# Transformer block with attention, gated linear attention, spatial gating and feed-forward

A Trainium2 kernel in Tile, and a series of changes to it. Each change is traced through the code, then its result is given.

The kernel normalises 256 rows of `x`, runs three branches on them, merges the gated branch outputs through `w_o`, and adds a feed-forward of four phases into the residual `h`. The products with `w_in`, the `w_br` weights, `w_o`, `w_ff1` and `w_ff2` use a high and a low float32r part; VectorE and ScalarE make the parts and TensorE accumulates three products per block in PSUM. The second half is a list of `Group` objects whose `pieces` are plain quads (`P`) or seven-product quads (`S`, pieces `A` and `B`), with weights fetched ahead into the three slots of `fraw`. After some groups, `g.last` queues transposes (`turns`), and these queue `block_sums` and then its `split`, one piece apart, through `todo`. `tc.manual_schedule(engines=ORDERED)` keeps TensorE, ScalarE, VectorE and SP in code order, and Tile supplies the semaphores and the slots.

## The inputs

The reference program's inputs, by name, type and shape:

~~~text
x: float32 [1, 256, 2048]
rpe_table: float32 [32, 4]
norm1_g: float32 [1, 2048]
w_in: float32 [1, 2048, 11792]
q_norm_g: float32 [1, 128]
k_norm_g: float32 [1, 128]
gla_lr_w: float32 [1, 16, 512]
gla_lr_b: float32 [1, 512]
gla_out_g: float32 [1, 256]
sg_ln_g: float32 [1, 512]
sg_ln_b: float32 [1, 512]
sg_w: float32 [1, 4, 128, 128]
sg_b: float32 [1, 4, 128]
w_br_a: float32 [1, 512, 2048]
w_br_b: float32 [1, 1024, 2048]
w_br_c: float32 [1, 512, 2048]
w_o: float32 [1, 2048, 2048]
norm2_g: float32 [1, 2048]
w_ff1: float32 [1, 2048, 8192]
w_ff2: float32 [1, 8192, 2048]
~~~

## The kernel

This version passes the check below.

~~~python
import math
from contextlib import ExitStack
import numpy as np
import concourse.bass as bass
import concourse.tile as tile
from concourse import mybir
from concourse._compat import with_exitstack
from concourse.masks import make_identity
F32 = mybir.dt.float32
F32R = mybir.dt.float32r
I32 = mybir.dt.int32
AF = mybir.ActivationFunctionType
ALU = mybir.AluOpType
AX = mybir.AxisListType
P = 128
T = 256
NT = 2
D = 2048
KT = D // P
HD = 128
NH = 4
DV = 256
CH = 64
LR = 16
FF = 4 * D
NB = 32
EPS = 1e-6
NEG = -1e30
GW = 512
KQ = 2
KL = 4
XC = 512
ORDERED = {mybir.EngineType.PE, mybir.EngineType.Activation, mybir.EngineType.DVE, mybir.EngineType.SP}
NT4 = 8
C_QA, C_KA, C_VA = 0, 512, 1024
C_QB, C_KB, C_VB, C_RB = 1536, 2048, 2560, 3584
C_LR = 4608
C_VC = 4624 + 512
C_GATE = 5648
PADS = (56, 24, 56)
ORDER = "P0 P1 P2 S3 P4 S5 S6 P7".split()
ORDER_F2 = "P0 P2 S1 S3 P4 S5 S6 P7".split()
ORDER_O = "P0 P1 P6 P7 S2 P4 S3 P5".split()
ORDER_G = "P0 P1 S2 S3 P4 S5 S6 P7".split()
def seven_of(order):
    return [int(c[1]) for c in order if c[0] == "S"]
def rpe_onehot():
    n = np.arange(T - 1, -1, -1)
    exact = NB // 2
    nf = np.maximum(n, 1).astype(np.float32)
    large = exact + (np.log(nf / exact) / math.log(128 / exact) * (NB - exact)).astype(np.int32)
    b = np.where(n < exact, n, np.minimum(large, NB - 1))
    return (np.arange(NB)[:, None] == b[None, :]).astype(np.float32)
@with_exitstack
def trunk(ctx: ExitStack, tc: tile.TileContext, x, rpe_table, norm1_g, w_in, q_norm_g, k_norm_g,
          gla_lr_w, gla_lr_b, gla_out_g, sg_ln_g, sg_ln_b, sg_w, sg_b, w_br_a, w_br_b, w_br_c,
          w_o, norm2_g, w_ff1, w_ff2, onehot, out):
    nc = tc.nc
    mm = nc.tensor.matmul
    cpool = ctx.enter_context(tc.tile_pool(name="cpool", bufs=1))
    acts = ctx.enter_context(tc.tile_pool(name="acts", bufs=1))
    gpool = ctx.enter_context(tc.tile_pool(name="gpool", bufs=1))
    cpool.tile([P, PADS[0]], F32, name="pad0")
    gpool.tile([P, PADS[1]], F32, name="pad1")
    rpad = ctx.enter_context(tc.tile_pool(name="rpad", bufs=1, side="right"))
    rpad.tile([P, PADS[2]], F32, name="pad2")
    w_ctx = tc.tile_pool(name="wpool", bufs=3, side="right")
    wpool = w_ctx.__enter__()
    early_ctx = tc.tile_pool(name="early", bufs=1)
    early = early_ctx.__enter__()
    psum = ctx.enter_context(tc.tile_pool(name="psum", bufs=8, space=bass.MemoryType.PSUM))
    dpool = ctx.enter_context(tc.tile_pool(name="dpool", bufs=1, space=bass.MemoryType.DRAM))
    def bank(name):
        return psum.tile([P, 512], F32, tag="ps", name=name)
    V_N2, V_Q, V_K, V_SB = 0, KT, KT + 1, KT + 2
    NV = V_SB + NH
    rows1 = early.tile([KT, P], F32, name="rows1")
    h = cpool.tile([P, NT, D], F32, name="h")
    ident = cpool.tile([P, P], F32, name="ident")
    make_identity(nc, ident)
    rows2 = early.tile([NV, P], F32, name="rows2")
    nc.gpsimd.dma_start(rows2[V_N2:V_N2 + KT, :], norm2_g.rearrange("o (k p) -> (o k) p", p=P))
    nc.gpsimd.dma_start(rows2[V_Q:V_Q + 1, :], q_norm_g)
    nc.gpsimd.dma_start(rows2[V_K:V_K + 1, :], k_norm_g)
    nc.gpsimd.dma_start(rows2[V_SB:V_SB + NH, :], sg_b[0])
    rpe = early.tile([NB, NH], F32, name="rpe")
    nc.gpsimd.dma_start(rpe, rpe_table)
    oneh = early.tile([NB, T], F32, name="oneh")
    nc.gpsimd.dma_start(oneh, onehot)
    lrwb = early.tile([LR + 1, 512], F32, name="lrwb")
    nc.gpsimd.dma_start(lrwb[:LR, :], gla_lr_w[0])
    nc.gpsimd.dma_start(lrwb[LR:LR + 1, :], gla_lr_b)
    og = early.tile([P, DV], F32, name="og")
    nc.gpsimd.dma_start(og, gla_out_g.to_broadcast([P, DV]))
    lng = early.tile([P, 512], F32, name="lng")
    nc.gpsimd.dma_start(lng, sg_ln_g.to_broadcast([P, 512]))
    lnb = early.tile([P, 512], F32, name="lnb")
    nc.gpsimd.dma_start(lnb, sg_ln_b.to_broadcast([P, 512]))
    sgw = early.tile([P, NH, P], F32, name="sgw")
    nc.gpsimd.dma_start(sgw, sg_w[0].rearrange("g t s -> t g s"))
    def tri(name, op, pat, cm):
        t = early.tile([P, P], F32, name=name)
        nc.gpsimd.memset(t, 1.0)
        nc.gpsimd.affine_select(out=t, in_=t, compare_op=op, fill=0.0, base=0,
                                pattern=[[pat, P]], channel_multiplier=cm)
        return t
    upper = tri("upper", ALU.is_ge, 1, -1)
    cum = tri("cum", ALU.is_ge, 1, -1)
    nc.gpsimd.memset(cum[0:CH, CH:P], 0.0)
    rest = tri("rest", ALU.is_gt, -1, 1)
    nc.gpsimd.memset(rest[CH:P, 0:CH], 0.0)
    cum_r = early.tile([P, P], F32R, name="cum_r")
    nc.gpsimd.tensor_copy(cum_r, cum)
    rest_r = early.tile([P, P], F32R, name="rest_r")
    nc.gpsimd.tensor_copy(rest_r, rest)
    cind = early.tile([P, 2], F32, name="cind")
    nc.gpsimd.memset(cind, 0.0)
    nc.gpsimd.memset(cind[0:CH, 0:1], 1.0)
    nc.gpsimd.memset(cind[CH:P, 1:2], 1.0)
    def v3(t, a):
        return t.rearrange("p (a b) -> p a b", a=a)
    pending = []
    def later(fn=None):
        pending.append(fn)
    def step():
        if pending:
            fn = pending.pop(0)
            if fn is not None:
                fn()
    def drain():
        while pending:
            step()
    def rsqrt(dst, a, shape):
        s = early.tile(shape, F32, tag=f"rs_s{shape[1]}", name="rs_s", bufs=2)
        nc.scalar.activation(s, a, AF.Sqrt)
        nc.vector.reciprocal(dst, s)
        t = early.tile(shape, F32, tag=f"rs_t{shape[1]}", name="rs_t", bufs=2)
        nc.vector.tensor_mul(t, dst, dst)
        nc.vector.tensor_mul(t, t, a)
        nc.vector.tensor_scalar(t, t, -0.5, 1.5, op0=ALU.mult, op1=ALU.add)
        nc.vector.tensor_mul(dst, dst, t)
    def split_ps(dst, ps, scale=None):
        hi, lo = dst[..., 0:T], dst[..., T:2 * T]
        if scale is None:
            nc.scalar.activation(hi, ps, AF.Copy)
            nc.vector.tensor_tensor(lo, ps, hi.bitcast(F32), ALU.subtract)
        else:
            n = scale.shape[1]
            for j in range(n):
                nc.scalar.activation(hi[:, j, :], ps[:, j, :], AF.Copy, scale=scale[:, j:j + 1])
            for j in range(n):
                nc.vector.scalar_tensor_tensor(lo[:, j, :], ps[:, j, :], scale[:, j:j + 1], hi[:, j, :].bitcast(F32),
                                               op0=ALU.mult, op1=ALU.subtract)
    def fetch(src, r0, c0, w, parts=1, half=None):
        raw = wpool.tile([P, KL, GW], F32, tag="wraw", name="wraw", bufs=3)
        per = KL // parts
        for j in range(0, KL, per):
            rj = r0 + j * P
            if half is not None and 2 * j == KL:
                half()
            nc.sync.dma_start(raw[:, j:j + per, :w],
                              src[rj:rj + per * P, c0:c0 + w].rearrange("(k p) c -> p k c", p=P))
        return raw
    def split_w(raw, j0, w, parts=1):
        hi = wpool.tile([P, KQ, GW], F32R, tag="whi", name="whi", bufs=3)
        lo = wpool.tile([P, KQ, GW], F32R, tag="wlo", name="wlo", bufs=3)
        per = KQ // parts
        for j in range(0, KQ, per):
            src = raw[:, j0 + j:j0 + j + per, :w]
            nc.scalar.activation(hi[:, j:j + per, :w], src, AF.Copy)
            nc.vector.tensor_tensor(lo[:, j:j + per, :w], src, hi[:, j:j + per, :w].bitcast(F32), ALU.subtract)
        return hi, lo
    def weights(src, r0, nk, c0, w):
        for l in range(0, nk, KL):
            raw = fetch(src, r0 + l * P, c0, w)
            for j in range(0, KL, KQ):
                yield split_w(raw, j, w)
    def products(ps, act, k0, q, nk, hi, lo, w):
        for tt in range(NT):
            for j in range(KQ):
                k = q * KQ + j
                xh = act[:, k0 + k, tt * P:(tt + 1) * P]
                xl = act[:, k0 + k, T + tt * P:T + (tt + 1) * P]
                mm(ps[tt][:, :w], xh, hi[:, j, :w], start=(k == 0), stop=False)
                mm(ps[tt][:, :w], xh, lo[:, j, :w], start=False, stop=False)
                mm(ps[tt][:, :w], xl, hi[:, j, :w], start=False, stop=(k == nk - 1))
    def group_a(src, r0, nk, c0, w, act, k0=0):
        ps = [bank(f"ga{tt}") for tt in range(NT)]
        for q, (hi, lo) in enumerate(weights(src, r0, nk, c0, w)):
            products(ps, act, k0, q, nk, hi, lo, w)
            step()
        return ps
    def transpose4(ps, srcs):
        for i, s in enumerate(srcs):
            nc.tensor.transpose(ps[:, i * P:(i + 1) * P], s, ident)
    def columns(rows, n, name):
        ps = bank("cols")
        nc.tensor.transpose(ps[:, :n], rows, ident[:n, :n])
        t = cpool.tile([P, n], F32, name=name)
        nc.vector.tensor_copy(t, ps[:, :n])
        return t
    g1 = []
    xT = acts.tile([P, KT, 2 * T], F32R, tag="act0", name="xT")
    yT = acts.tile([P, KT, 2 * T], F32R, tag="act1", name="yT")
    def xt_pair(kp):
        ps = bank("xt")
        transpose4(ps, [h[:, tt, (2 * kp + j) * P:(2 * kp + j + 1) * P] for j in range(2) for tt in range(NT)])
        split_ps(xT[:, 2 * kp:2 * kp + 2, :], v3(ps, 2), g1[0][:, 2 * kp:2 * kp + 2])
    def load_x(c0, c1):
        nc.sync.dma_start(h[:, :, c0:c1], x[0, :, c0:c1].rearrange("(t p) c -> p t c", p=P))
    rb = early.tile([NB, NH, P], F32, name="rb")
    def first_group(c0):
        with tc.manual_schedule(engines=ORDERED):
            ps = [bank(f"ga{tt}") for tt in range(NT)]
            wts = {}
            warm = early.tile([P, 1], F32, name="warm")
            nc.vector.memset(warm, 1.0)
            nc.scalar.activation(warm, warm, AF.Sqrt)
            load_x(0, 256)
            nc.sync.dma_start(rows1, norm1_g.rearrange("o (k p) -> (o k) p", p=P))
            g1.append(columns(rows1, KT, "g1"))
            for q in range(KT // KQ + 1):
                if q < KT // KQ:
                    if q == 0:
                        raw = fetch(w_in[0], 0, c0, 512, parts=KL, half=lambda: load_x(256, 512))
                    elif q % 2 == 0:
                        load_x(q * 256, q * 256 + 512)
                        raw = fetch(w_in[0], q * KQ * P, c0, 512, parts=2)
                    xt_pair(q)
                    wts[q] = split_w(raw, q % 2 * KQ, 512, parts=KQ)
                    if q >= 4:
                        squares(q - 4)
                if q:
                    products(ps, xT, 0, q - 1, KT, *wts.pop(q - 1), 512)
            stats()
            cols = columns(rows2, NV, "cols")
            nc.vector.tensor_copy(rb, rpe.rearrange("b (h o) -> b h o", o=1).to_broadcast([NB, NH, P]))
        return ps, cols
    br_ctx = tc.tile_pool(name="br", bufs=1)
    br = br_ctx.__enter__()
    def t4(name):
        return br.tile([P, 1024], F32, tag="t4", name=name, bufs=NT4)
    def mask4(m):
        return m.bitcast(I32).rearrange("p (o t) -> p o t", o=1).to_broadcast([P, NH, P])
    r = gpool.tile([P, NT], F32, name="r")
    rq = early.tile([P, NT], F32, name="rq")
    rh = early.tile([P, NT], F32, name="rh")
    ssq = early.tile([P, NT, D // XC], F32, name="ssq")
    def squares(c):
        for tt in range(NT):
            junk = early.tile([P, XC], F32, tag="junk", name="junk")
            nc.scalar.activation(junk, h[:, tt, c * XC:(c + 1) * XC], AF.Square, accum_out=ssq[:, tt, c:c + 1])
    def stats():
        a = early.tile([P, NT], F32, name="st_a")
        nc.vector.tensor_reduce(out=a, in_=ssq, axis=AX.X, op=ALU.add)
        nc.vector.tensor_scalar(a, a, 1.0 / D, EPS, op0=ALU.mult, op1=ALU.add)
        rsqrt(r, a, [P, NT])
        nc.vector.tensor_scalar(rq, r, HD ** -0.5, None, op0=ALU.mult)
        nc.vector.tensor_mul(rh, r, r)
        nc.vector.tensor_scalar(rh, rh, 1.0 / HD, None, op0=ALU.mult)
    bias = [br.tile([P, NH, (tt + 1) * P], F32, name=f"bias{tt}") for tt in range(NT)]
    BW = 3 * P
    def bias_rows():
        bdram = dpool.tile([P, NH, BW], F32, name="bdram")
        for hp in range(2):
            ps = bank("pbias")
            for j in range(2):
                mm(ps[:, j * T:(j + 1) * T], rb[:, 2 * hp + j, :], oneh, start=True, stop=True)
            brow = v3(t4("brow")[:, :2 * BW], 2)
            nc.vector.memset(brow[:, :, T:], NEG)
            nc.vector.tensor_copy(brow[:, :, :T], v3(ps, 2))
            nc.gpsimd.dma_start(bdram[:, 2 * hp:2 * hp + 2, :], brow)
        for tt in range(NT):
            nc.gpsimd.dma_start(bias[tt], bass.AP(tensor=bdram.tensor, offset=bdram.offset + T - 1 - tt * P,
                                                  ap=[[NH * BW - 1, P], [BW, NH], [1, (tt + 1) * P]]))
    qk = {}
    def qk_norm(which, pqk, vg):
        sq, s8 = t4("sq"), early.tile([P, NT * NH], F32, tag="s8", name="s8", bufs=2)
        for tt in range(NT):
            nc.scalar.activation(sq[:, tt * 512:(tt + 1) * 512], pqk[tt], AF.Square)
        nc.vector.tensor_reduce(out=s8, in_=v3(sq, NT * NH), axis=AX.X, op=ALU.add)
        for tt in range(NT):
            sl = s8[:, tt * NH:(tt + 1) * NH]
            nc.vector.tensor_scalar(sl, sl, rh[:, tt:tt + 1], EPS, op0=ALU.mult, op1=ALU.add)
        r8 = early.tile([P, NT * NH], F32, tag="r8", name="r8", bufs=2)
        rsqrt(r8, s8, [P, NT * NH])
        qn = t4("qn")
        for tt in range(NT):
            sl = r8[:, tt * NH:(tt + 1) * NH]
            nc.vector.tensor_scalar(sl, sl, r[:, tt:tt + 1], None, op0=ALU.mult)
            nc.vector.tensor_tensor(v3(qn[:, tt * 512:(tt + 1) * 512], NH), v3(pqk[tt], NH),
                                    sl.rearrange("p (h o) -> p h o", o=1).to_broadcast([P, NH, HD]), ALU.mult)
        qk[which] = dst = v3(t4(which), NH)
        def turn(tt):
            ps = bank("qkt")
            transpose4(ps, [qn[:, (tt * NH + hh) * P:(tt * NH + hh + 1) * P] for hh in range(NH)])
            nc.scalar.activation(dst[:, :, tt * P:(tt + 1) * P], v3(ps, NH), AF.Copy, scale=cols[:, vg:vg + 1])
        later()
        later(lambda: turn(0))
        later(lambda: turn(1))
    sc, pT = {}, {}
    def scores(qi):
        n = (qi + 1) * P
        sc[qi] = s = br.tile([P, NH, n], F32, name=f"sc{qi}") if qi == 0 else v3(t4("sc1"), NH)
        per = 512 // n
        for b in range(NH // per):
            ps = bank("psc")
            for j in range(per):
                hh = b * per + j
                mm(ps[:, j * n:(j + 1) * n], qk["qT"][:, hh, qi * P:(qi + 1) * P], qk["kT"][:, hh, 0:n],
                   start=True, stop=True)
            nc.vector.scalar_tensor_tensor(s[:, b * per:(b + 1) * per, :], v3(ps, per), HD ** -0.5,
                                           bias[qi][:, b * per:(b + 1) * per, :], op0=ALU.mult, op1=ALU.add)
        nm = early.tile([P, NH], F32, tag="nm", name="nm", bufs=2)
        nc.vector.tensor_reduce(out=nm, in_=s, axis=AX.X, op=ALU.max, negate=True)
        sm = early.tile([P, NH], F32, tag="sm", name="sm", bufs=2)
        for hh in range(NH):
            nc.scalar.activation(s[:, hh, :], s[:, hh, :], AF.Exp, bias=nm[:, hh:hh + 1], accum_out=sm[:, hh:hh + 1])
        nc.vector.reciprocal(sm, sm)
        for hh in range(NH):
            nc.vector.tensor_scalar(s[:, hh, :], s[:, hh, :], sm[:, hh:hh + 1], None, op0=ALU.mult)
    def probs_t(qi, si):
        if si not in pT:
            pT[si] = v3(t4("pT0"), NH) if si == 0 else br.tile([P, NH, P], F32, name="pT1")
        ps = bank("ppt")
        transpose4(ps, [sc[qi][:, hh, si * P:(si + 1) * P] for hh in range(NH)])
        t0 = (qi - si) * P
        nc.scalar.activation(pT[si][:, :, t0:t0 + P], v3(ps, NH), AF.Copy)
    def attend(hp, va):
        ps = bank("pya")
        for j in range(2):
            hh = 2 * hp + j
            o = ps[:, j * T:(j + 1) * T]
            mm(o, va[:, 0, hh * P:(hh + 1) * P], pT[0][:, hh, :], start=True, stop=False, skip_group_check=True)
            mm(o[:, P:T], va[:, 1, hh * P:(hh + 1) * P], pT[1][:, hh, :], start=False, stop=True,
               skip_group_check=True)
        split_ps(yT[:, 2 * hp:2 * hp + 2, :], v3(ps, 2))
    pqa, cols = first_group(C_QA)
    qk_norm("qT", pqa, V_Q)
    pka = group_a(w_in[0], 0, KT, C_KA, 512, xT)
    qk_norm("kT", pka, V_K)
    later(bias_rows)
    pva = group_a(w_in[0], 0, KT, C_VA, 512, xT)
    va = v3(t4("va"), NT)
    for tt in range(NT):
        nc.scalar.activation(va[:, tt, :], pva[tt], AF.Copy, scale=r[:, tt:tt + 1])
    lrs = early.tile([P, NT, LR], F32, name="lrs")
    lrT = early.tile([LR + 1, T], F32, name="lrT")
    nc.vector.memset(lrT, 1.0)
    dec = early.tile([P, NT, NH, 2], F32, name="dec")
    G16 = 1.0 / 16.0
    dk = {}
    def lr_turn():
        ps = bank("lrt")
        for tt in range(NT):
            nc.tensor.transpose(ps[:LR, tt * P:(tt + 1) * P], lrs[:, tt, :], ident)
        nc.vector.tensor_copy(lrT[:LR, :], ps[:LR, :T])
    def log_sig():
        dk["la"] = la = v3(t4("la"), NT)
        pz = [bank("pz") for tt in range(NT)]
        sp = v3(t4("sp"), NT)
        for tt in range(NT):
            mm(pz[tt], lrT[:, tt * P:(tt + 1) * P], lrwb, start=True, stop=True)
        for tt in range(NT):
            nc.scalar.activation(sp[:, tt, :], pz[tt], AF.Abs)
        nc.scalar.activation(sp, sp, AF.Exp, scale=-1.0)
        nc.scalar.activation(sp, sp, AF.Ln, bias=1.0)
        for tt in range(NT):
            nc.vector.scalar_tensor_tensor(la[:, tt, :], pz[tt], 0.0, sp[:, tt, :], op0=ALU.min, op1=ALU.subtract)
        for e in ("lah", "lal"):
            dk[e] = br.tile([P, NT, 512], F32R, tag="t4r", name=e, bufs=2)
        nc.scalar.activation(dk["lah"], la, AF.Copy)
        nc.vector.tensor_tensor(dk["lal"], la, dk["lah"].bitcast(F32), ALU.subtract)
        for e in ("e1", "e2", "e3"):
            dk[e] = v3(t4(e), NT)
    def decays(tt):
        la = dk["la"][:, tt, :]
        pb, pr = bank("pb"), bank("pr")
        for ps, tri_r in ((pb, cum_r), (pr, rest_r)):
            mm(ps, tri_r, dk["lah"][:, tt, :], start=True, stop=False)
            mm(ps, tri_r, dk["lal"][:, tt, :], start=False, stop=True)
        pd = bank("pd")
        for hh in range(NH):
            mm(pd[:, 2 * hh:2 * hh + 2], la[:, hh * P:(hh + 1) * P], cind, start=True, stop=True)
        nc.scalar.activation(dk["e1"][:, tt, :], pb, AF.Exp, scale=G16)
        nc.scalar.activation(dk["e2"][:, tt, :], pb, AF.Exp, scale=-G16)
        nc.scalar.activation(dk["e3"][:, tt, :], pr, AF.Exp, scale=G16)
        nc.scalar.activation(dec[:, tt, :, :].rearrange("p h c -> p (h c)"), pd[:, :2 * NH], AF.Exp, scale=G16)
    wT = early.tile([P, NH, P], F32, name="wT")
    nc.gpsimd.memset(wT, 0.0)
    def w_turn():
        ps = bank("pwt")
        transpose4(ps, [sgw[:, g, :] for g in range(NH)])
        nc.vector.copy_predicated(wT, mask4(upper), v3(ps, NH))
    def mix(tt):
        ps = bank("pmx")
        for g in range(NH):
            mm(ps[:, g * P:(g + 1) * P], wT[:, g, :], v[:, tt, g * P:(g + 1) * P], start=True, stop=True)
        for g in range(NH):
            nc.vector.scalar_tensor_tensor(u[:, tt, g * P:(g + 1) * P], ps[:, g * P:(g + 1) * P],
                                           cols[:, V_SB + g:V_SB + g + 1], u[:, tt, g * P:(g + 1) * P],
                                           op0=ALU.add, op1=ALU.mult)
    def mix_turn(gp):
        ps = bank("pyc")
        transpose4(ps, [u[:, tt, (2 * gp + j) * P:(2 * gp + j + 1) * P] for j in range(2) for tt in range(NT)])
        k = 3 * NH + 2 * gp
        split_ps(yT[:, k:k + 2, :], v3(ps, 2))
    later(lambda: scores(0))
    later(lambda: scores(1))
    u, v = v3(t4("u"), NT), v3(t4("v"), NT)
    cuts = (0, 348, 694, 2 * 512 + LR)
    ends = (0, LR, LR + 512, 2 * 512 + LR)
    for c0, c1 in zip(cuts, cuts[1:]):
        pc = group_a(w_in[0], 0, KT, C_LR + c0, c1 - c0, xT)
        for i in range(3):
            a, b = max(c0, ends[i]), min(c1, ends[i + 1])
            if a >= b:
                continue
            for tt in range(NT):
                src = pc[tt][:, a - c0:b - c0]
                if i == 0:
                    nc.vector.tensor_scalar(lrs[:, tt, a:b], src, r[:, tt:tt + 1], None, op0=ALU.mult)
                else:
                    nc.scalar.activation((u, v)[i - 1][:, tt, a - ends[i]:b - ends[i]], src, AF.Gelu_apprx_tanh,
                                         scale=r[:, tt:tt + 1])
        if c0 == 0:
            later(lambda: probs_t(0, 0))
            later(lr_turn)
            later(lambda: probs_t(1, 0))
            later(lambda: probs_t(1, 1))
            later(log_sig)
            later(w_turn)
        elif c1 < cuts[-1]:
            later(lambda: attend(0, va))
            later(lambda: decays(0))
            later(lambda: attend(1, va))
            later(lambda: decays(1))
    mv = early.tile([P, NT, 2], F32, name="mv")
    for tt in range(NT):
        bs = early.tile([P, 6], F32, tag="bs", name="bs", bufs=2)
        nc.vector.bn_stats(bs, v[:, tt, :])
        nc.vector.bn_aggr(mv[:, tt, :], bs)
    va2 = early.tile([P, NT], F32, name="va2")
    nc.vector.tensor_scalar(va2, mv[:, :, 1], EPS, None, op0=ALU.add)
    vr = early.tile([P, NT], F32, name="vr")
    rsqrt(vr, va2, [P, NT])
    for tt in range(NT):
        vt = v[:, tt, :]
        nc.vector.tensor_scalar(vt, vt, mv[:, tt, 0:1], vr[:, tt:tt + 1], op0=ALU.subtract, op1=ALU.mult)
        nc.vector.tensor_mul(vt, vt, lng)
        nc.vector.tensor_add(vt, vt, lnb)
    for _ in range(3):
        later()
    for tt in range(NT):
        later(lambda tt=tt: mix(tt))
    later()
    for gp in range(2):
        later(lambda gp=gp: mix_turn(gp))
    pq = group_a(w_in[0], 0, KT, C_QB, 512, xT)
    qd, ki, ke = dk["e1"], dk["e2"], dk["e3"]
    for tt in range(NT):
        nc.vector.scalar_tensor_tensor(qd[:, tt, :], pq[tt], rq[:, tt:tt + 1], qd[:, tt, :], op0=ALU.mult, op1=ALU.mult)
    qdT, kiT = v3(t4("qdT"), NH), v3(t4("kiT"), NH)
    def qd_turn(src, dst, tt):
        ps = bank("qkt")
        transpose4(ps, [src[:, tt, hh * P:(hh + 1) * P] for hh in range(NH)])
        nc.scalar.activation(dst[:, :, tt * P:(tt + 1) * P], v3(ps, NH), AF.Copy)
    later(lambda: qd_turn(qd, qdT, 0))
    later(lambda: qd_turn(qd, qdT, 1))
    pk = group_a(w_in[0], 0, KT, C_KB, 512, xT)
    for tt in range(NT):
        nc.vector.scalar_tensor_tensor(ki[:, tt, :], pk[tt], r[:, tt:tt + 1], ki[:, tt, :], op0=ALU.mult, op1=ALU.mult)
        nc.vector.scalar_tensor_tensor(ke[:, tt, :], pk[tt], r[:, tt:tt + 1], ke[:, tt, :], op0=ALU.mult, op1=ALU.mult)
    later(lambda: qd_turn(ki, kiT, 0))
    later(lambda: qd_turn(ki, kiT, 1))
    amt = t4("am")
    nc.gpsimd.memset(amt, 0.0)
    def intra(tt):
        ps = bank("pam")
        for hh in range(NH):
            mm(ps[:, hh * P:(hh + 1) * P], kiT[:, hh, tt * P:(tt + 1) * P], qdT[:, hh, tt * P:(tt + 1) * P],
               start=True, stop=True)
        nc.vector.copy_predicated(v3(amt[:, tt * 512:(tt + 1) * 512], NH), mask4(cum), v3(ps, NH))
    later(lambda: intra(0))
    later(lambda: intra(1))
    am = amt.rearrange("p (n h t) -> p n h t", n=NT, h=NH)
    vb, ob, gate, st = {}, {}, {}, {}
    def states(hp, c):
        if c == 0:
            st[hp, 0] = v3(t4("st01"), 2)
            st[hp, 2] = br.tile([P, 512], F32, tag="st2", name="st2", bufs=2)
        dst = st[hp, 2] if c == 2 else st[hp, 0][:, c, :]
        tt, r0 = c // 2, (c % 2) * CH
        ps = bank("pst")
        for j in range(2):
            hh = 2 * hp + j
            mm(ps[:, j * DV:(j + 1) * DV], ke[r0:r0 + CH, tt, hh * P:(hh + 1) * P],
               vb[hp][r0:r0 + CH, tt, j * DV:(j + 1) * DV], start=True, stop=True)
        if c == 0:
            nc.vector.tensor_copy(dst, ps)
        else:
            for j in range(2):
                nc.vector.scalar_tensor_tensor(dst[:, j * DV:(j + 1) * DV], st[hp, 0][:, c - 1, j * DV:(j + 1) * DV],
                                               dec[:, tt, 2 * hp + j, c % 2:c % 2 + 1], ps[:, j * DV:(j + 1) * DV],
                                               op0=ALU.mult, op1=ALU.add)
    osq = early.tile([P, 2, NT, 2], F32, name="osq")
    def outputs(hp, tt):
        if tt == 0:
            ob[hp] = v3(t4("ob"), NT)
        ps = bank("po")
        for j in range(2):
            hh = 2 * hp + j
            o = ps[:, j * DV:(j + 1) * DV]
            mm(o, am[:, tt, hh, :], vb[hp][:, tt, j * DV:(j + 1) * DV], start=True, stop=False, skip_group_check=True)
            for cc in range(2):
                c = 2 * tt + cc
                if c:
                    s = st[hp, 2] if c == 3 else st[hp, 0][:, c - 1, :]
                    mm(o[cc * CH:(cc + 1) * CH, :], qdT[:, hh, c * CH:(c + 1) * CH], s[:, j * DV:(j + 1) * DV],
                       start=False, stop=True, skip_group_check=True)
        nc.scalar.activation(ob[hp][:, tt, :], ps, AF.Copy)
        for j in range(2):
            junk = early.tile([P, XC], F32, tag="junk", name="junk")
            nc.scalar.activation(junk[:, :DV], ob[hp][:, tt, j * DV:(j + 1) * DV], AF.Square,
                                 accum_out=osq[:, hp, tt, j:j + 1])
    def out_norm(hp):
        o4 = osq[:, hp].rearrange("p t j -> p (t j)")
        nc.vector.tensor_scalar(o4, o4, 1.0 / DV, EPS, op0=ALU.mult, op1=ALU.add)
        r4 = early.tile([P, 2 * NT], F32, tag="r4", name="r4", bufs=2)
        rsqrt(r4, o4, [P, 2 * NT])
        for tt in range(NT):
            for j in range(2):
                o = ob[hp][:, tt, j * DV:(j + 1) * DV]
                nc.vector.scalar_tensor_tensor(o, o, r4[:, 2 * tt + j:2 * tt + j + 1],
                                               gate[hp][:, tt, j * DV:(j + 1) * DV], op0=ALU.mult, op1=ALU.mult)
    def out_turn(hp, i):
        ps = bank("ybt")
        transpose4(ps, [ob[hp][:, tt, (2 * i + j) * P:(2 * i + j + 1) * P] for j in range(2) for tt in range(NT)])
        k = NH + 4 * hp + 2 * i
        split_ps(yT[:, k:k + 2, :], v3(ps, 2))
    for hp in range(2):
        pvb = group_a(w_in[0], 0, KT, C_VB + hp * 512, 512, xT)
        vb[hp] = v3(t4("vb"), NT)
        for tt in range(NT):
            nc.scalar.activation(vb[hp][:, tt, :], pvb[tt], AF.Copy, scale=r[:, tt:tt + 1])
        for c in range(3):
            later(lambda hp=hp, c=c: states(hp, c))
        later()
        for tt in range(NT):
            later(lambda hp=hp, tt=tt: outputs(hp, tt))
        prb = group_a(w_in[0], 0, KT, C_RB + hp * 512, 512, xT)
        gate[hp] = v3(t4("gate"), NT)
        for tt in range(NT):
            gv = gate[hp][:, tt, :]
            nc.scalar.activation(gv, prb[tt], AF.Sigmoid, scale=r[:, tt:tt + 1])
            nc.vector.scalar_tensor_tensor(gv, prb[tt], r[:, tt:tt + 1], gv, op0=ALU.mult, op1=ALU.mult)
            for j in range(2):
                nc.vector.tensor_mul(gv[:, j * DV:(j + 1) * DV], gv[:, j * DV:(j + 1) * DV], og)
        later(lambda hp=hp: out_norm(hp))
        later()
        for i in range(2):
            later(lambda hp=hp, i=i: out_turn(hp, i))
    pg = [group_a(w_in[0], 0, KT, C_GATE, 512, xT)]
    drain()
    br_ctx.__exit__(None, None, None)
    early_ctx.__exit__(None, None, None)
    ffp = ctx.enter_context(tc.tile_pool(name="ffp", bufs=1, reuse_waits="tile"))
    hsq = gpool.tile([P, NT, 4], F32, name="hsq")
    r2 = gpool.tile([P, NT], F32, name="r2")
    hs = gpool.tile([P, NT], F32, name="hs")
    def kinds_of(pairs, tag, bufs, per):
        out = {}
        for i in range(0, len(pairs), per):
            t = ffp.tile([P, per, 2, 4, P], F32R, tag=tag, name="kinds", bufs=bufs)
            out.update({kp: t[:, j] for j, kp in enumerate(pairs[i:i + per])})
        return out
    def block_sums(a, s):
        b = a.rearrange("p j (t c) -> p (j t) c", c=P)
        nc.vector.tensor_sub(b[:, 3], b[:, 1], b[:, 3])
        nc.vector.tensor_sub(b[:, 1], b[:, 0], b[:, 1])
        nc.vector.tensor_sub(b[:, 0], b[:, 3], b[:, 0])
        nc.vector.tensor_add(b[:, 2], b[:, 2], b[:, 0])
        def split():
            nc.scalar.activation(s[:, 0], b, AF.Copy)
            nc.vector.tensor_tensor(s[:, 1], b, s[:, 0].bitcast(F32), ALU.subtract)
        return split
    def both(fns):
        def go():
            rest = [r for r in [f() for f in fns] if r]
            return both(rest) if rest else None
        return go if fns else None
    def turn_into(dst, ks, srcs, gain=None, kinds={}, fn=AF.Copy):
        banks, halves, rest = [], [], []
        for s in srcs:
            banks.append(bank("tt"))
            transpose4(banks[-1], s)
        for k, ps in zip(ks, banks):
            a = ffp.tile([P, 2, T], F32, tag="half", name="half", bufs=3)
            halves.append(a)
            if gain is None:
                nc.scalar.activation(a, v3(ps, 2), fn)
            else:
                for j in range(2):
                    nc.scalar.activation(a[:, j, :], v3(ps, 2)[:, j, :], fn, scale=gain[:, k + j:k + j + 1])
        for k, a in zip(ks, halves):
            if dst is not None:
                split_ps(dst[:, k:k + 2, :], a)
            if k // 2 in kinds:
                rest.append(lambda a=a, s=kinds[k // 2]: block_sums(a, s))
        return both(rest)
    W2 = 2 * GW
    class Group:
        def __init__(self, src, r0, c0, act, sums, order, first, last, k0=0):
            self.src, self.r0, self.c0, self.act, self.sums, self.order = src, r0, c0, act, sums, order
            self.k0 = k0
            self.first, self.last = first, last
            self.banks, self.done = {}, {}
            z = sum(c[0] == "S" for c in order)
            p = len(order) - z
            self.total = dict(c11=6 * p + 3 * z, c12=6 * p + 3 * z, c21=6 * p + 3 * z, c22=6 * p,
                              P1=3 * z, P5=3 * z, P6=3 * z, P7=3 * z)
        def three(self, role, ah, al, wh, wl):
            if role not in self.banks:
                self.banks[role], self.done[role] = bank(role), 0
            for a, w in ((ah, wh), (ah, wl), (al, wh)):
                n = self.done[role]
                mm(self.banks[role], a, w, start=(n == 0), stop=(n == self.total[role] - 1))
                self.done[role] = n + 1
    def block(g, kp, tt, j):
        k, a = g.k0 + 2 * kp + j, made[g.act] if isinstance(g.act, str) else g.act
        return a[:, k, tt * P:(tt + 1) * P], a[:, k, T + tt * P:T + (tt + 1) * P]
    def kind(g, kp, i):
        return g.sums[kp][:, 0, i, :], g.sums[kp][:, 1, i, :]
    def fetch2(g, kp):
        raw = ffp.tile([P, 2, W2], F32, tag="fraw", name="fraw", bufs=3)
        nc.sync.dma_start(raw, g.src[g.r0 + 2 * kp * P:g.r0 + (2 * kp + 2) * P, g.c0:g.c0 + W2]
                          .rearrange("(k p) c -> p k c", p=P))
        return raw.rearrange("p k (c w) -> p (k c) w", c=2)
    slot = [0]
    def parts():
        i = slot[0] = (slot[0] + 1) % 3
        return (hlp.tile([P, 4, GW], F32R, tag=f"fhi{i}", name="fhi"),
                hlp.tile([P, 4, GW], F32R, tag=f"flo{i}", name="flo"))
    def split2(hi, lo, a, b, src, step=4):
        for i in range(a, b, step):
            e = min(b, i + step)
            nc.scalar.activation(hi[:, i:e], src[:, i - a:e - a], AF.Copy)
            nc.vector.tensor_tensor(lo[:, i:e], src[:, i - a:e - a], hi[:, i:e].bitcast(F32), ALU.subtract)
    def weight_sums(q, raws):
        raw = raws[q]
        ts = ffp.tile([P, 4, GW], F32, tag="fsum", name="fsum")
        raws[q] = raw, ts
        nc.vector.tensor_tensor(ts[:, 0:2], raw[:, 1:3], raw[:, 0:1].to_broadcast([P, 2, GW]), ALU.add)
        nc.vector.tensor_add(ts[:, 2], ts[:, 0], raw[:, 2])
        nc.vector.tensor_add(ts[:, 3], ts[:, 2], raw[:, 3])
    def prep(piece, raws):
        g, what, kp, q = piece
        raw = raws[q]
        hi, lo = parts()
        if what == "P":
            split2(hi, lo, 0, 4, raw, 2 if q == 0 else 4)
        elif what == "A":
            split2(hi, lo, 0, 3, raw[0][:, 1:4])
        else:
            raw, ts = raws.pop(q)
            split2(hi, lo, 0, 4, ts, 2)
        return hi, lo
    def multiply(piece, w, half=None):
        g, what, kp, q = piece
        hi, lo = w
        if what == "P":
            for tt in range(NT):
                for j in range(2):
                    for c in range(2):
                        g.three(f"c{tt + 1}{2 - c}", *block(g, kp, tt, j), hi[:, 2 * j + c], lo[:, 2 * j + c])
                if tt == 0 and half is not None:
                    half()
        else:
            if what == "A":
                todo = (("P1", block(g, kp, 0, 0)), ("c12", kind(g, kp, 2)), ("c11", block(g, kp, 0, 1)))
            else:
                todo = (("P5", kind(g, kp, 3)), ("P7", kind(g, kp, 1)), ("P6", kind(g, kp, 0)),
                        ("c21", block(g, kp, 1, 1)))
            for i, (role, a) in enumerate(todo):
                g.three(role, *a, hi[:, i], lo[:, i])
    def new_u():
        return ffp.tile([P, 4, GW], F32, tag="fu", name="fu", bufs=3)
    def seven(g):
        b = g.banks
        u = new_u()
        nc.scalar.activation(u[:, 1], b["P1"], AF.Copy)
        nc.vector.tensor_add(u[:, 0], u[:, 1], b["P6"])
        nc.vector.tensor_add(u[:, 3], u[:, 0], b["P7"])
        nc.vector.tensor_sub(u[:, 0], b["P5"], u[:, 0])
        nc.vector.tensor_sub(u[:, 2], b["P5"], u[:, 3])
        return u
    def turns(dst, n, c, src, gain, kinds, fn):
        return turn_into(dst, [n * 8 + c * 4 + 2 * jp for jp in range(2)],
                  [[src(tt, (c * 4 + 2 * jp + j) * P) for j in range(2) for tt in range(NT)] for jp in range(2)],
                  gain, kinds, fn)
    def residual(n):
        def into(tt, c, src):
            hv = h[:, tt, n * W2 + c * GW:n * W2 + (c + 1) * GW]
            nc.vector.tensor_add(hv, src, hv)
        def first(g):
            u = seven(g)
            for tt, c in ((0, 1), (1, 1), (0, 0), (1, 0)):
                into(tt, c, u[:, 2 * tt + c])
        def squares_of(c):
            for tt in range(NT):
                u = ffp.tile([P, 2, T], F32, tag="half", name="half", bufs=3).rearrange("p j t -> p (j t)")
                hv = h[:, tt, n * W2 + c * GW:n * W2 + (c + 1) * GW]
                nc.scalar.activation(u, hv, AF.Square, accum_out=hsq[:, tt, 2 * n + c:2 * n + c + 1])
        def last(g):
            for c in (1, 0):
                for tt in range(NT):
                    into(tt, c, g.banks[f"c{tt + 1}{2 - c}"])
            def src(tt, c0):
                return h[:, tt, n * W2 + c0:n * W2 + c0 + P]
            def norm():
                squares_of(1)
                squares_of(0)
                if n:
                    nc.vector.tensor_reduce(out=hs, in_=hsq, axis=AX.X, op=ALU.add)
                    nc.vector.tensor_scalar(hs, hs, 1.0 / D, EPS, op0=ALU.mult, op1=ALU.add)
                    return root
                return None
            def root():
                nc.scalar.activation(r2, hs, AF.Sqrt)
                nc.vector.reciprocal(r2, r2)
                t = gpool.tile([P, NT], F32, name="rt")
                nc.vector.tensor_mul(t, r2, r2)
                nc.vector.tensor_mul(t, t, hs)
                nc.vector.tensor_scalar(t, t, -0.5, 1.5, op0=ALU.mult, op1=ALU.add)
                nc.vector.tensor_mul(r2, r2, t)
            return [None, lambda: turns(made["hT"], n, 1, src, n2c, hS, AF.Copy),
                    lambda: turns(made["hT"], n, 0, src, n2c, hS, AF.Copy), norm]
        return first, last
    def square_in(ph, n):
        def first(g):
            g.u = seven(g)
        def last(g):
            b, u = g.banks, g.u
            if not fS:
                fS.update(kinds_of(seven_of(ORDER_F2), "xs", 1, 4))
                made["fT"] = acts.tile([P, KT, 2 * T], F32R, tag="act1", name="fT")
            for i, name in ((1, "c11"), (3, "c21"), (0, "c12"), (2, "c22")):
                nc.vector.tensor_add(u[:, i], u[:, i], b[name])
            def relu(c):
                for tt in range(NT):
                    nc.scalar.activation(u[:, 2 * tt + c], u[:, 2 * tt + c], AF.Relu,
                                         scale=r2[:, tt:tt + 1])
            def src(tt, c0):
                return u[:, 2 * tt + c0 // GW, c0 % GW:c0 % GW + P]
            return [lambda: (relu(1), relu(0)) and None, lambda: turns(made["fT"], n, 1, src, None, fS, AF.Square),
                    lambda: turns(made["fT"], n, 0, src, None, fS, AF.Square)]
        return first, last
    def add_in(ph, n):
        out_now = ph == FF // D - 1
        ends = out_now and n == 1
        def into(tt, c, src):
            hv = h[:, tt, n * W2 + c * GW:n * W2 + (c + 1) * GW]
            nc.vector.tensor_add(hv, src, hv)
            return hv
        def first(g):
            g.u = u = seven(g)
            if ends:
                for tt, c in ((0, 1), (1, 1), (0, 0), (1, 0)):
                    into(tt, c, u[:, 2 * tt + c])
        def last(g):
            for tt in range(NT):
                for c in range(2):
                    hv = into(tt, c, g.banks[f"c{tt + 1}{2 - c}"])
                    if ends:
                        c0 = n * W2 + c * GW
                        nc.sync.dma_start(out[0, tt * P:(tt + 1) * P, c0:c0 + GW], hv)
            if not ends:
                nc.gpsimd.dma_start(h[:, :, n * W2:(n + 1) * W2], g.u.rearrange("p (t c) w -> p t (c w)", t=NT),
                                    accum_op=ALU.add)
                if out_now:
                    nc.gpsimd.dma_start(out[0, :, n * W2:(n + 1) * W2].rearrange("(t p) c -> p t c", p=P),
                                        h[:, :, n * W2:(n + 1) * W2])
            return []
        return first, last
    def gate_in(i, hf):
        def first(g):
            g.u = seven(g)
        def last(g):
            b, u = g.banks, g.u
            gates[i, hf] = u
            for j, name in ((1, "c11"), (3, "c21"), (0, "c12"), (2, "c22")):
                nc.vector.tensor_add(u[:, j], u[:, j], b[name])
            def sigmoid():
                for tt in range(NT):
                    v = u[:, 2 * tt:2 * tt + 2]
                    nc.scalar.activation(v, v, AF.Sigmoid, scale=r[:, tt:tt + 1])
            if (i, hf) == (2, 1):
                mS.update(kinds_of(seven_of(ORDER_O), "xs", 1, 4))
                return [sigmoid, lambda: merged_turn(0, 1, gates[0, 0])]
            return [sigmoid]
        return first, last
    def merged_turn(n, c, m):
        def src(tt, c0):
            return m[:, 2 * tt + c0 // GW, c0 % GW:c0 % GW + P]
        return turns(mT, n, c, src, None, mS, AF.Copy)
    def branch_in(i, hf):
        def last(g):
            u = gates[i, hf]
            for tt in range(NT):
                for c in (1, 0):
                    v = u[:, 2 * tt + c]
                    nc.vector.tensor_mul(v, g.banks[f"c{tt + 1}{2 - c}"], v)
            if i:
                m = gates[0, hf]
                nc.vector.tensor_add(m, m, u)
            if (i, hf) == (2, 1):
                hS.update(kinds_of(seven_of(ORDER), "fu", 3, 2))
                made["hT"] = acts.tile([P, KT, 2 * T], F32R, tag="act0", name="hT")
                return [None, lambda: merged_turn(1, 1, m), lambda: merged_turn(1, 0, m)]
            if (i, hf) == (1, 1):
                return [None, lambda: merged_turn(0, 0, gates[0, 0])]
            return []
        return lambda g: None, last
    gates, mS, hS, fS = {}, {}, {}, {}
    n2c = cols[:, V_N2:V_N2 + KT]
    mT = yT
    made = {}
    xS = kinds_of(seven_of(ORDER_G), "xs", 1, 4)
    groups = []
    for hf in range(2):
        for i, (wsrc, k0, nk) in enumerate(((w_br_a, 0, 4), (w_br_b, 4, 8), (w_br_c, 12, 4))):
            if (i, hf) != (0, 0):
                groups.append(Group(w_in[0], 0, C_GATE + i * D + hf * W2, xT, xS, ORDER_G, *gate_in(i, hf)))
            groups.append(Group(wsrc[0], 0, hf * W2, yT, {}, [f"P{j}" for j in range(nk // 2)], *branch_in(i, hf), k0))
    for n in range(2):
        groups.append(Group(w_o[0], 0, n * W2, mT, mS, ORDER_O, *residual(n)))
    for ph in range(FF // D):
        for n in range(2):
            groups.append(Group(w_ff1[0], 0, ph * D + n * W2, "hT", hS, ORDER, *square_in(ph, n)))
        for n in range(2):
            groups.append(Group(w_ff2[0], ph * D, n * W2, "fT", fS, ORDER_F2, *add_in(ph, n)))
    pieces, quads = [], []
    for g in groups:
        for c in g.order:
            kp = int(c[1])
            pieces += [(g, w, kp, len(quads)) for w in ("P" if c[0] == "P" else "AB")]
            quads.append((g, kp))
    raws, wts, after = {}, {}, []
    LEAD = 2
    def ready(i):
        if i < len(pieces):
            q = pieces[i][3]
            while len(fetched) < min(q + 3, len(quads)):
                raws[len(fetched)] = fetch2(*quads[len(fetched)])
                fetched.append(1)
            wts[i] = prep(pieces[i], raws)
            if i + 1 < len(pieces) and pieces[i + 1][1] == "A":
                weight_sums(pieces[i + 1][3], raws)
    def xs_turn(kp):
        srcs = [h[:, tt, (2 * kp + j) * P:(2 * kp + j + 1) * P] for j in range(2) for tt in range(NT)]
        return turn_into(None, [2 * kp], [srcs], g1[0], xS)
    todo = {}
    def run(i, when):
        for fn in todo.pop((i, when), ()):
            rest = fn and fn()
            if rest:
                todo.setdefault((i + 1, "early"), []).insert(0, rest)
    fetched = []
    with tc.manual_schedule(engines=ORDERED):
        u = gates[0, 0] = new_u()
        def first_sigmoid(c):
            for tt in range(NT):
                nc.scalar.activation(u[:, 2 * tt + c], pg[c][tt], AF.Sigmoid, scale=r[:, tt:tt + 1])
        first_sigmoid(0)
        ps = [bank(f"ga{tt}") for tt in range(NT)]
        pg.append(ps)
        src, ahead, rest = weights(w_in[0], 0, KT, C_GATE + 512, 512), [], []
        ahead.append(next(src))
        ahead.append(next(src))
        pairs = seven_of(ORDER_G)
        for q in range(KT // KQ):
            if q + 2 < KT // KQ:
                ahead.append(next(src))
            rest = [r for r in [f() for f in rest] if r]
            products(ps, xT, 0, q, KT, *ahead.pop(0), 512)
            if pairs:
                rest.append(xs_turn(pairs.pop(0)))
        w_ctx.__exit__(None, None, None)
        hlp = ctx.enter_context(tc.tile_pool(name="hlp", bufs=1, side="right", reuse_waits="tile"))
        for i in range(LEAD):
            ready(i)
        first_sigmoid(1)
        for i, piece in enumerate(pieces):
            g = piece[0]
            ends = i + 1 == len(pieces) or pieces[i + 1][0] is not g
            if ends:
                g.first(g)
            ready(i + LEAD)
            run(i, "early")
            multiply(piece, wts.pop(i), half=lambda: run(i, "half"))
            run(i, "half")
            run(i, "late")
            if ends:
                for (d, when), fn in zip(((1, "early"), (1, "late"), (2, "half"), (3, "early")), g.last(g)):
                    todo.setdefault((i + d, when), []).append(fn)
_INS = ['x', 'rpe_table', 'norm1_g', 'w_in', 'q_norm_g', 'k_norm_g', 'gla_lr_w', 'gla_lr_b', 'gla_out_g',
        'sg_ln_g', 'sg_ln_b', 'sg_w', 'sg_b', 'w_br_a', 'w_br_b', 'w_br_c', 'w_o', 'norm2_g', 'w_ff1', 'w_ff2']
def kernel(**inputs):
    import concourse.bacc as _bacc
    from concourse.bass_utils import run_bass_kernel_spmd as _run
    nc = _bacc.Bacc("TRN2", target_bir_lowering=False, num_devices=1)
    arrays, args = {}, []
    for name in _INS + ['onehot']:
        a = rpe_onehot() if name == 'onehot' else np.ascontiguousarray(inputs[name])
        arrays[f"in_{name}_dram"] = a
        args.append(nc.dram_tensor(f"in_{name}_dram", a.shape, mybir.dt.from_np(a.dtype), kind="ExternalInput").ap())
    args.append(nc.dram_tensor("out_0_dram", (1, T, D), F32, kind="ExternalOutput").ap())
    with tile.TileContext(nc) as tc:
        trunk(tc, *args)
    r = _run(nc, [arrays], core_ids=[0])
    return r.results[0]["out_0_dram"]
~~~

## The check

Each version is built for the chip and then run in the instruction-level simulator with its race detector on. The run must end, and the outputs must be finite and agree with the reference within bounds. A version can fail by a data race (a PSUM bank conflict among them), a semaphore race, a deadlock, NaN or inf, wrong values, a read of memory that it has not written, or a refusal by the build. The simulator fills memory that was never written with NaN and refuses most reads of bytes that still belong to an earlier tile. Tile gives a tile its slot at its first write; tiles of one tag take their slots in the order in which the code first writes them, while other ready work may be reordered; a deadlock over slots is found when the kernel is built.

## Change 1, to the kernel above

~~~diff
--- before.py
+++ after.py
@@ -838,7 +838,7 @@
         for n in range(2):
             groups.append(Group(w_ff1[0], 0, ph * D + n * W2, "hT", hS, ORDER, *square_in(ph, n)))
         for n in range(2):
-            groups.append(Group(w_ff2[0], ph * D, n * W2, "fT", fS, ORDER_F2, *add_in(ph, n)))
+            groups.append(Group(w_ff2[0], ph * D, n * W2, "fT", fS, ORDER, *add_in(ph, n)))
     pieces, quads = [], []
     for g in groups:
         for c in g.order:
~~~

The two `w_ff2` groups of every phase now walk their quads in `ORDER` instead of `ORDER_F2`, while `fS` is still built from `seven_of(ORDER_F2)`. Two things are to be checked: whether every `S` quad that `ORDER` gives these groups has its entry in `fS` filled before `kind` reads it, and whether each `fT` block is written before `multiply` reaches it in the new sequence.

`ORDER` has `S` quads 3, 5 and 6, and `fS` has the keys 1, 3, 5 and 6, so each lookup by `kind` finds an entry. Let i be the last piece of a `w_ff1` group. `turns` runs after piece i+1 and again inside i+2; `block_sums` follows one piece later and `split` one more. Pair 3 is filled during the second `w_ff1` group. In the first `w_ff2` group pair 6 is filled before piece i+3 and pair 5 before i+4, while S5 starts at i+7 and S6 at i+9. Pair 1 is filled and left unread.

`fT` pairs 0 to 3 are written during the second `w_ff1` group. Pairs 6 and 7 follow P0 (i+1), and pairs 4 and 5 are written inside P1 (i+2). `ORDER` reaches P4 at i+6 and P7 at i+11, so each read follows its write in code and Tile makes the matmul wait. Of tag `half`, one tile (pair 3 or 6) awaits its `split` while the next turn takes two, which fits `bufs=3`.

Verdict: it passes the check.

Result: the version passed the check.

## Change 2, on top of change 1

~~~diff
--- before.py
+++ after.py
@@ -39,7 +39,7 @@
 C_GATE = 5648
 PADS = (56, 24, 56)
 ORDER = "P0 P1 P2 S3 P4 S5 S6 P7".split()
-ORDER_F2 = "P0 P2 S1 S3 P4 S5 S6 P7".split()
+ORDER_F2 = "P0 P1 S2 S3 P4 S5 S6 P7".split()
 ORDER_O = "P0 P1 P6 P7 S2 P4 S3 P5".split()
 ORDER_G = "P0 P1 S2 S3 P4 S5 S6 P7".split()
 def seven_of(order):
@@ -742,7 +742,7 @@
         def last(g):
             b, u = g.banks, g.u
             if not fS:
-                fS.update(kinds_of(seven_of(ORDER_F2), "xs", 1, 4))
+                fS.update(kinds_of(seven_of(ORDER), "xs", 1, 4))
                 made["fT"] = acts.tile([P, KT, 2 * T], F32R, tag="act1", name="fT")
             for i, name in ((1, "c11"), (3, "c21"), (0, "c12"), (2, "c22")):
                 nc.vector.tensor_add(u[:, i], u[:, i], b[name])
@@ -756,8 +756,7 @@
                     lambda: turns(made["fT"], n, 0, src, None, fS, AF.Square)]
         return first, last
     def add_in(ph, n):
-        out_now = ph == FF // D - 1
-        ends = out_now and n == 1
+        ends = ph == FF // D - 1
         def into(tt, c, src):
             hv = h[:, tt, n * W2 + c * GW:n * W2 + (c + 1) * GW]
             nc.vector.tensor_add(hv, src, hv)
@@ -777,9 +776,6 @@
             if not ends:
                 nc.gpsimd.dma_start(h[:, :, n * W2:(n + 1) * W2], g.u.rearrange("p (t c) w -> p t (c w)", t=NT),
                                     accum_op=ALU.add)
-                if out_now:
-                    nc.gpsimd.dma_start(out[0, :, n * W2:(n + 1) * W2].rearrange("(t p) c -> p t c", p=P),
-                                        h[:, :, n * W2:(n + 1) * W2])
             return []
         return first, last
     def gate_in(i, hf):
~~~

`fS` is now built from `ORDER`, `ORDER_F2` is redefined, and in the last phase both `add_in` groups add into `h` directly and store from `nc.sync`. Two things are to be checked: whether both column halves of `out` are stored from `h` after every contribution has been added, and whether `fS` holds every pair that `kind` looks up for the `w_ff2` groups.

`FF // D - 1` is 3, so `ends` is true for both groups of phase 3. There `first` adds the four parts of `u` into `h`, and `last` adds the four banks, storing `hv` after each addition. `c0` takes 0, 512, 1024 and 1536, each for two values of `tt`: eight stores cover 256 × 2048. Phases 0 to 2 add the banks through `into` and `g.u` through the accumulating DMA on the same columns, and Tile orders the later additions behind that DMA. Every store therefore reads a finished sum, and the removed `nc.gpsimd` store has no case left to serve.

`fS` is built from `seven_of(ORDER)`, the pairs 3, 5 and 6, and the `w_ff2` groups walk `ORDER`, so `kind` asks for exactly these. Their producers fit tag `half`: the `c=1` turn leaves one tile pending (pair 3 or pair 6), and the `c=0` turn takes two more, three of `bufs=3`. No remaining line reads `ORDER_F2`, so its new value changes nothing.

Verdict: it passes the check.

Result: the version passed the check.

## Change 3, to the kernel above

~~~diff
--- before.py
+++ after.py
@@ -39,7 +39,7 @@
 C_GATE = 5648
 PADS = (56, 24, 56)
 ORDER = "P0 P1 P2 S3 P4 S5 S6 P7".split()
-ORDER_F2 = "P0 P2 S1 S3 P4 S5 S6 P7".split()
+ORDER_F2 = "P0 P1 S2 S3 P4 S5 S6 P7".split()
 ORDER_O = "P0 P1 P6 P7 S2 P4 S3 P5".split()
 ORDER_G = "P0 P1 S2 S3 P4 S5 S6 P7".split()
 def seven_of(order):
~~~

`ORDER_F2` now multiplies pair 1 as a plain quad and pair 2 through the seven-product scheme, for the `w_ff2` groups and the `fS` keys alike. Two things are to be checked: whether the `fS` sums for pair 2 are written before `kind` reads them, and whether the `start` and `stop` flags from `Group.total` still match the products each bank receives.

`fS` now has keys 2, 3, 5 and 6. In code, pair 2's `split` stands in the second `w_ff1` group, ahead of S2 in `w_ff2`, so that read is placed after its write. `Group.total` counts the order itself: four `P` and four `S` quads give 36 products for `c11` and 12 for `P1`, and the flags match.

What decides is tag `half`, `bufs=3`. Let i be the last piece of the first `w_ff1` group. After piece i+1, `turns` with `c=1` writes the tiles of pairs 2 and 3. Both are keys, so both tiles stay live until their `split` at "early" of i+3. Inside i+2, `turns` with `c=0` writes pair 0's tile into the third slot, then needs a fourth for pair 1.

`turn_into` writes both halves before any `split_ps`. ScalarE keeps code order, so pair 0's `split_ps` and both `split` calls stand behind the write that waits. No slot can come free; later weight splits stall too, and `fraw` fills up.

Verdict: it deadlocks.

Result: the version deadlocked.

~~~text
DeadlockException: Deadlock detected!
Tile half_5924 (needed by I-5925, InstActivation from kernel.py::601) is waiting for a slot of tag 'half' (without tag= or offset=, a tile's tag is its name) of pool 'ffp' (bufs=3); all of that tag's slots are held by half_5878, half_5880, half_5922.
Tile fraw_5996 (needed by I-5997, InstDMACopy from kernel.py::636) is waiting for a slot of tag 'fraw' (without tag= or offset=, a tile's tag is its name) of pool 'ffp' (bufs=3); all of that tag's slots are held by fraw_5826, fraw_5886, fraw_5976.
If the tiles on a line above must be live at the same time, raise bufs= for their tag or give some of them another tag.
  line 918, in kernel: with tile.TileContext(nc) as tc:
~~~

## Change 4, on top of change 2

~~~diff
--- before.py
+++ after.py
@@ -39,7 +39,6 @@
 C_GATE = 5648
 PADS = (56, 24, 56)
 ORDER = "P0 P1 P2 S3 P4 S5 S6 P7".split()
-ORDER_F2 = "P0 P1 S2 S3 P4 S5 S6 P7".split()
 ORDER_O = "P0 P1 P6 P7 S2 P4 S3 P5".split()
 ORDER_G = "P0 P1 S2 S3 P4 S5 S6 P7".split()
 def seven_of(order):
@@ -756,7 +755,8 @@
                     lambda: turns(made["fT"], n, 0, src, None, fS, AF.Square)]
         return first, last
     def add_in(ph, n):
-        ends = ph == FF // D - 1
+        out_now = ph == FF // D - 1
+        ends = out_now and n == 1
         def into(tt, c, src):
             hv = h[:, tt, n * W2 + c * GW:n * W2 + (c + 1) * GW]
             nc.vector.tensor_add(hv, src, hv)
~~~

`ORDER_F2` is deleted, and `ends` in `add_in` is again true only for the last phase's `n == 1` group, with `out_now` as a helper. Two things are to be checked: whether every column of `out` is stored by some DMA after its last addition into `h`, and whether no remaining line evaluates the name `ORDER_F2`.

`out_now` is true for `ph` 3, and `ends` asks for `n == 1` as well. The version it starts from has one store to `out`, `nc.sync.dma_start(out[0, tt * P:(tt + 1) * P, c0:c0 + GW], hv)`, under `if ends:`. With `n == 1`, `c0 = n * W2 + c * GW` is 1024 or 1536, so these four stores cover columns 1024 to 2047.

For `ph` 3 and `n == 0`, `last` adds the four banks into `h`, and the `if not ends:` branch issues only the DMA with `accum_op=ALU.add`. `h` gets its complete sum in columns 0 to 1023, but no instruction moves those columns to `out`. `out_now` has no use other than inside `ends`.

The name `ORDER_F2` is no trouble: `square_in` calls `seven_of(ORDER)`, and both feed-forward groups are passed `ORDER`. The build therefore completes, and 256 rows by 1024 columns of `out` remain memory that was never written, which the simulator holds as NaN.

Verdict: it produces NaN or inf.

Result: the version produced NaN or inf.

~~~text
output 0 (1, 256, 2048): relative error nan (under 2e-2 is asked for); farthest at (0, 0, 0): nan for 82.51313781738281; 262144 of 524288 elements are not finite
~~~

## Change 5, on top of change 1

~~~diff
--- before.py
+++ after.py
@@ -742,7 +742,7 @@
         def last(g):
             b, u = g.banks, g.u
             if not fS:
-                fS.update(kinds_of(seven_of(ORDER_F2), "xs", 1, 4))
+                fS.update(kinds_of(seven_of(ORDER), "xs", 1, 4))
                 made["fT"] = acts.tile([P, KT, 2 * T], F32R, tag="act1", name="fT")
             for i, name in ((1, "c11"), (3, "c21"), (0, "c12"), (2, "c22")):
                 nc.vector.tensor_add(u[:, i], u[:, i], b[name])
~~~

`fS` is now allocated for the pairs of `seven_of(ORDER)` instead of `seven_of(ORDER_F2)`. Two things are to be checked: whether every pair that `kind` looks up for the `w_ff2` groups is a key of `fS`, and whether each part of the `xs` tile that is read has first been written by the split in `block_sums`.

The `w_ff2` groups walk `ORDER`, whose `S` quads are 3, 5 and 6, and `seven_of(ORDER)` gives `fS` exactly these keys. Every index that `kind` uses is present. `turns` makes sums only where `k // 2 in kinds`: pair 3 after the first `w_ff1` group, pairs 5 and 6 after the second.

`kinds_of` with `per` 4 allocates one `xs` tile; quarters 0, 1 and 2 go to pairs 3, 5 and 6. Quarter 3 is neither written nor read. For each key `split` writes `s[:, 0]` and `s[:, 1]` over all four blocks, which is everything that `kind` addresses. With i the last piece of the second `w_ff1` group, pair 6 is split before piece i+3 and pair 5 before i+4; S5 reads from i+7 and S6 from i+9. Pair 3 is split one group earlier. While pair 3's or pair 6's `half` tile awaits its `split`, the next turn takes two tiles, so three of `bufs=3` are in use and ScalarE's writes go on.

Verdict: it passes the check.

Result: the version passed the check.

## Change 6, to the kernel above

~~~diff
--- before.py
+++ after.py
@@ -777,9 +777,6 @@
             if not ends:
                 nc.gpsimd.dma_start(h[:, :, n * W2:(n + 1) * W2], g.u.rearrange("p (t c) w -> p t (c w)", t=NT),
                                     accum_op=ALU.add)
-                if out_now:
-                    nc.gpsimd.dma_start(out[0, :, n * W2:(n + 1) * W2].rearrange("(t p) c -> p t c", p=P),
-                                        h[:, :, n * W2:(n + 1) * W2])
             return []
         return first, last
     def gate_in(i, hf):
~~~

The `out_now` branch in `add_in`, a `nc.gpsimd` DMA from `h` to `out` after the accumulating DMA, is removed. Two things are to be checked: whether the first `W2` columns of `out` are stored by some instruction in the last phase, and whether `h` holds the complete sum wherever a remaining store to `out` reads it.

`ends = out_now and n == 1` is true for one group only, `ph` 3 with `n == 1`. With the branch gone, the single statement that writes `out` is the `nc.sync.dma_start` under `if ends:`. Its `c0 = n * W2 + c * GW` takes 1024 and 1536, so its four stores cover columns 1024 to 2047 for both row tiles. In the `n == 0` group of phase 3, `last` adds the banks into `h`, issues the DMA with `accum_op=ALU.add`, and returns an empty list. Nothing stores columns 0 to 1023.

The remaining stores read sound data. For `ph` 3 and `n == 1`, `first` has added the four parts of `u` into `h`, and each store follows the bank addition for the same `tt` and `c`. Tile orders these additions behind the accumulating DMAs of earlier phases.

Half of `out`, 256 rows by 1024 columns, is thus never written. The simulator fills such memory with NaN, and on a chip those columns would hold no computed value either.

Verdict: it produces NaN or inf.

Result: the version produced NaN or inf.

~~~text
output 0 (1, 256, 2048): relative error nan (under 2e-2 is asked for); farthest at (0, 0, 0): nan for 82.51388549804688; 262144 of 524288 elements are not finite
~~~
